# A change to a kernel

A Trainium2 kernel in raw Bass. Each change is traced through the code before it is run; then its result is given, and at the end why.

## The inputs

From the reference program:

~~~python
D_MODEL = 1024
BATCH = 1
SEQ = 256
DEPTH = 2
CHUNK = 64
GDN_HEADS = 4
GDN_DK = 128
GDN_DV = 128
CONV_K = 4
GDN_QK = GDN_HEADS * GDN_DK
GDN_V = GDN_HEADS * GDN_DV
CONV_CH = 2 * GDN_QK + GDN_V
SWA_Q_HEADS = 8
SWA_KV_HEADS = 2
SWA_HEAD_DIM = 64
SWA_Q = SWA_Q_HEADS * SWA_HEAD_DIM
SWA_KV = SWA_KV_HEADS * SWA_HEAD_DIM
WINDOW = 128
WINDOW_CHUNKS = WINDOW // CHUNK
ROT_DIM = SWA_HEAD_DIM // 4
ROPE_THETA = 500000.0
D_FF = 3584
N_EXPERTS = 8
TOP_K = 2
EPS = 1e-6
IN_SPLITS = (GDN_QK, GDN_QK, GDN_V, GDN_V, GDN_HEADS, GDN_HEADS,
             SWA_Q, SWA_KV, SWA_KV, D_MODEL, D_MODEL)
IN_WIDTH = sum(IN_SPLITS)
kernel_name = "hybrid_gdn_swa_moe_block"
~~~

The reference program's inputs, by name, type and shape:

~~~text
x: float32 [1, 256, 1024]
c: float32 [1, 1024]
positions: int32 [1, 256]
ada_w: float32 [2, 1024, 6144]
ada_b: float32 [2, 6144]
norm_mix_w: float32 [2, 1024]
norm_ffn_w: float32 [2, 1024]
w_in: float32 [2, 1024, 4872]
conv_w: float32 [2, 4, 1536]
a_log: float32 [2, 4]
dt_bias: float32 [2, 4]
gdn_norm_w: float32 [2, 128]
sinks: float32 [2, 8]
w_a_out: float32 [2, 512, 1024]
w_b_out: float32 [2, 512, 1024]
w_mix_out: float32 [2, 1024, 1024]
ffn_w_gate: float32 [1, 1024, 3584]
ffn_w_up: float32 [1, 1024, 3584]
ffn_w_down: float32 [1, 3584, 1024]
router_w: float32 [1, 1024, 8]
router_b: float32 [1, 8]
moe_w_gate: float32 [1, 8, 1024, 3584]
moe_w_up: float32 [1, 8, 1024, 3584]
moe_w_down: float32 [1, 8, 3584, 1024]
final_norm_w: float32 [1024]
~~~

## The kernel

This version passes the check below. Parts that the changes do not touch are left out, as marked.

~~~python
import math
from contextlib import ExitStack
import numpy as np
import concourse.bass as bass
from concourse import mybir
F32 = mybir.dt.float32
F32R = mybir.dt.float32r
BF16 = mybir.dt.bfloat16
I32 = mybir.dt.int32
ALU = mybir.AluOpType
ACT = mybir.ActivationFunctionType
AX = mybir.AxisListType
P = 128
# ... lines 14 to 16 left out
ROPE_THETA = 500000.0
def build_program(nc, x, c, positions, ada_w, ada_b, norm_mix_w, norm_ffn_w, w_in, conv_w, a_log,
                  dt_bias, gdn_norm_w, sinks, w_a_out, w_b_out, w_mix_out, ffn_w_gate, ffn_w_up,
                  ffn_w_down, router_w, router_b, moe_w_gate, moe_w_up, moe_w_down, final_norm_w, out):
    D = x.shape[2]
    T = x.shape[1]
    L = ada_w.shape[0]
    KO = D // P
    TB = T // P
# ... lines 26 to 29 left out
    DH = CHUNK
# ... lines 31 to 35 left out
    ROT = DH // 4
    HALF = ROT // 2
# ... lines 38 to 48 left out
    for q in range(NQA):
        for kh in range(2):
            units.append((("ada", 0, q, kh), False))
    ada0 = [("ada", 0, q, kh) for q in range(NQA, NQ) for kh in range(2)]
# ... lines 53 to 75 left out
    ada1 = [("ada", 1, q, kh) for q in range(NQ) for kh in range(2)]
# ... lines 77 to 87 left out
    u_of = {k: n for n, (k, _) in enumerate(units)}
# ... lines 89 to 116 left out
    def unit_dram(key):
        kind, l = key[0], key[1]
        if kind == "ada":
# ... lines 120 to 140 left out
    with ctx:
# ... lines 142 to 149 left out
        xs = sb("xs", [P, TB, D])
# ... lines 151 to 153 left out
        ones = sb("ones", [P, P])
# ... lines 155 to 160 left out
        cols = sb("cols", [P, 2 * P])
# ... lines 162 to 165 left out
        adac = sb("adac", [P, L, 48])
        wsc = sb("wsc", [P, KO])
        eps_c = sb("eps_c", [P, 1])
        one_c = sb("one_c", [P, 1])
# ... lines 170 to 174 left out
        rope = sb("rope", [P, TB, 2, HALF])
# ... lines 176 to 189 left out
        def wk(at, *shape):
            n = int(np.prod(shape))
# ... lines 192 to 197 left out
        m_xn = wk(0, TB, D)
# ... lines 199 to 202 left out
        pos_i = wk(14848, 2 * TB)[:, 0:TB].bitcast(I32)
        ang = wk(14860, 6, TB * 2 * HALF)
        invf = wk(15060, 2 * HALF)
# ... lines 206 to 217 left out
        a_rt = wk(14080, 4, TB * 10 * HALF)
# ... lines 219 to 283 left out
        x_in = sem("x_in")
        setup_in = sem("setup_in")
        setup_b = sem("setup_b")
        zeroed = sem("zeroed")
        consts = sem("consts")
        pool_c = sem("pool_chain")
# ... lines 290 to 294 left out
        rope_pre = sem("rope_angles")
        rope_s = sem("rope_ready")
# ... lines 297 to 373 left out
        y_s = sem("y_ready")
        gtd_s = sem("gate_diag_ready")
        gt_ps = sem("gate_row_in_psum")
        gt_s = sem("gate_row_ready")
        mix_s = sem("mix_added")
        fs_s = sem("ffn_silu")
        fh_s = sem("ffn_hidden")
        fhh_s = sem("ffn_hidden_hi")
        fhl_s = sem("ffn_hidden_lo")
        logit_ps = sem("logits_in_psum")
        lg_s = sem("logits_ready")
        lge_s = sem("logit_exp")
        sel_s = sem("selection_ready")
        pos_ps = sem("positions_in_psum")
        route_s = sem("routing_ready")
        p_s = sem("perm_ready")
        ga_ps = sem("gather_in_psum")
        ga_s = sem("gather_read")
        xgh_s = sem("xg_hi_ready")
        xg_s = sem("xg_ready")
        pw_s = sem("weighted_perm_ready")
        pwt_ps = sem("weighted_perm_turned")
        pwt_s = sem("weighted_perm_T_ready")
        ms_s = sem("expert_silu")
        mh_s = sem("expert_hidden")
        mt_ps = sem("expert_hidden_turned")
        mhh_s = sem("expert_hidden_hi")
        mhl_s = sem("expert_hidden_lo")
        y_c = sem("expert_out_copied")
        cb_ps = sem("combine_in_psum")
        cb_s = sem("combined")
        fin_s = sem("final_rows_ready")
        stored = sem("stored")
        SETUP_IN = 16 * (2 * L + 4)
        SETUP_B = 16 * (7 + TB)
        landed_at, level = [], [0] * RING
        for u, (key, _) in enumerate(units):
            level[u % RING] += 16 * (G if key[0] == "wb" else 1)
            landed_at.append(level[u % RING])
        COL_NM, COL_NF, COL_CONV = 0, L * KO, 2 * L * KO
        COL_AB, COL_C, COL_GN = P, P + L * 48, P + L * 48 + KO
        att_reader = ["a"] * 3 + ["d"] * 6 + ["a"] * 2 + ["d"] * 2 + ["a"] * 4 + ["d"] * 2
        T_SCORE, T_TURN, T_PV = (3, 5), (9, 13), (11, 17)
        NTASK = len(att_reader)
        NATT_A = att_reader.count("a")
        NATT_D = att_reader.count("d")
        def att_freed(eng, l, t):
            r = att_reader[t]
            n = att_reader[:t + 1].count(r) + l * (NATT_A if r == "a" else NATT_D)
            eng.wait_ge(att_a if r == "a" else att_d, n)
# ... lines 424 to 430 stand in the diff
                sp.dma_start(prm_a[COL_NF + l * KO:COL_NF + (l + 1) * KO, :],
                             norm_ffn_w[l].rearrange("(r n) -> r n", n=P)).then_inc(setup_in, 16)
            sp.dma_start(prm_a[COL_CONV:P, :],
                         conv_w.rearrange("l j (t n) -> (l j t) n", n=P)).then_inc(setup_in, 16)
            sp.wait_ge(zeroed, 1)
            sp.dma_start(prm_b[0:L * 48, :],
                         ada_b.rearrange("l (t n) -> (l t) n", n=P)).then_inc(setup_in, 16)
            sp.dma_start(prm_b[L * 48:L * 48 + KO, :],
                         c[0].rearrange("(r n) -> r n", n=P)).then_inc(setup_in, 16)
            sp.dma_start(prm_b[L * 48 + KO:L * 48 + KO + L, :], gdn_norm_w).then_inc(setup_in, 16)
            def load(u):
                key = units[u][0]
                if u >= RING:
                    sp.wait_ge(taken, u - RING + 1)
                if key[0] == "wb":
                    dst = ring[:, u % RING, :].rearrange("p (k n) -> p k n", k=4)
                    for g in range(G):
                        src = w_b_out[key[1], g * J * DH:(g + 1) * J * DH,
                                      key[2] * 512:(key[2] + 1) * 512]
                        ins = sp.dma_start(dst[g * DH:(g + 1) * DH],
                                           src.rearrange("(j d) n -> d j n", d=DH))
                        ins.then_inc(landed[u % RING], 16)
                else:
                    src, k = unit_dram(key)
                    dst = ring[:, u % RING, :].rearrange("p (k n) -> p k n", k=k)
# ... lines 456 to 461 stand in the diff
            sp.dma_start(head_rows[:, 0:L * H],
                         a_log.rearrange("l h -> (l h)").partition_broadcast(P)).then_inc(setup_b, 16)
            sp.dma_start(head_rows[:, L * H:2 * L * H],
                         dt_bias.rearrange("l h -> (l h)").partition_broadcast(P)).then_inc(setup_b, 16)
            sp.dma_start(sink_rows[:].rearrange("p l h -> p (l h)"),
                         sinks.rearrange("l h -> (l h)").partition_broadcast(P)).then_inc(setup_b, 16)
            sp.dma_start(w_ba[:, 0],
                         k_rows(w_in[0, :, C_BA:C_BA + 8])).then_inc(setup_b, 16)
            sp.dma_start(w_ba[:, 1],
                         k_rows(w_in[1, :, C_BA:C_BA + 8])).then_inc(setup_b, 16)
            sp.dma_start(w_router[:],
                         k_rows(router_w[0])).then_inc(setup_b, 16)
            sp.dma_start(rb_row[:], router_b[0].partition_broadcast(P)).then_inc(setup_b, 16)
            for u in range(RING, U0):
                load(u)
            def expert_loads(item, e):
                for n, (kind, fc, half) in enumerate(moe_units):
                    sp.wait_ge(taken, U0 + n - RING + 1 + item * MU)
                    slot = n % RING
                    if kind == "d":
                        src = moe_w_down[0, e, fc * 512 + half * 256:fc * 512 + (half + 1) * 256, :]
                        k = 2
                    else:
                        w = moe_w_gate if kind == "g" else moe_w_up
                        src = w[0, e, half * 512:(half + 1) * 512, fc * 512:(fc + 1) * 512]
                        k = 4
                    sp.dma_start(ring[:, slot, :].rearrange("p (k n) -> p k n", k=k),
                                 k_rows(src)).then_inc(landed[slot], 16)
            with sp.Fori(0, E) as e:
                expert_loads(e, e)
            sp.wait_ge(route_s, 1)
            n_items = sp.value_load(meta[0:1, 0:1], min_val=E, max_val=E + 3)
            with sp.If(n_items > E):
                with sp.Fori(E, n_items) as item:
                    e = sp.value_load(meta[0:1, bass.ds(item - (E - 1), 1)], min_val=0, max_val=E - 1)
                    expert_loads(item, e)
            sp.dma_start(fw_row[:], final_norm_w.partition_broadcast(P)).then_inc(fin_s, 16)
            sp.wait_ge(out_s, 1)
            sp.dma_start(out[0].rearrange("(b p) d -> p b d", p=P), e_acc[:]).then_inc(stored, 16)
            sp.wait_ge(stored, 16)
        @block.gpsimd
        def _(pool):
            n_chain = [0]
            def link(ins):
                n_chain[0] += 1
                ins.then_inc(pool_c, 1)
                pool.wait_ge(pool_c, n_chain[0])
            def keep(view, pattern, base, mult, op=ALU.is_ge, fill=0.0):
                link(pool.affine_select(out=view, in_=view, compare_op=op, fill=fill, base=base,
                                        pattern=pattern, channel_multiplier=mult))
            pool.memset(prm_b, 0.0).then_inc(zeroed, 1)
            pool.memset(eps_c[:], EPS)
            pool.memset(one_c[:], 1.0)
            link(pool.memset(pick[:], 0.0))
            pool.memset(pick[:, NQ - 1:NQ], 1.0)
            link(pool.memset(ones[:], 1.0))
            link(pool.memset(ident[:], 0.0))
            pool.affine_select(out=ident[:], in_=ident[:], compare_op=ALU.not_equal, fill=1.0, base=0,
                               pattern=[[-1, P]], channel_multiplier=1).then_inc(consts, 1)
            for i in range(HALF):
                for k in range(2):
                    link(pool.memset(invf[:, k * HALF + i:k * HALF + i + 1],
                                     float(np.float32(ROPE_THETA) ** np.float32(-2.0 * i / ROT))))
            pool.tensor_copy(one_c[:], ones[:, 0:1]).then_inc(consts, 1)
            for m, base, cm, step in ((incl_blk, 0, -1, 1), (after_blk, -1, 1, -1), (before_blk, -1, -1, 1)):
                link(pool.memset(m[:], 1.0))
                keep(m[:], [[step, P]], base, cm)
                v = m[:].rearrange("p (b n) -> p b n", n=CHUNK)
                keep(v, [[-CHUNK, P // CHUNK], [0, CHUNK]], 0, 1)
                keep(v, [[CHUNK, P // CHUNK], [0, CHUNK]], CHUNK - 1, -1)
            for lev in range(7):
                w = 1 << (lev % 6)
                link(pool.memset(lev_f[:], 0.0))
                v = lev_f[:].rearrange("p (b n) -> p b n", n=2 * w)
                lo_half = v[:, :, 0:w] if lev < 6 else v[:, :, w:2 * w]
                link(pool.memset(lo_half, 1.0))
                nb = P // (2 * w)
                first = w if lev < 6 else 0
                keep(lo_half, [[-2 * w, nb], [0, w]], -first, 1)
                keep(lo_half, [[2 * w, nb], [0, w]], first + w - 1, -1)
                link(pool.tensor_copy(lev_mask[:, lev, :], lev_f[:]))
            link(pool.memset(am0[:], 0.0))
            link(pool.memset(am0[0:CHUNK, CHUNK:2 * CHUNK], NEG))
            link(pool.memset(am1[:], 0.0))
            link(pool.memset(am1[0:CHUNK, 0:CHUNK], NEG))
            link(pool.memset(am1[0:CHUNK, 3 * CHUNK:4 * CHUNK], NEG))
            pool.memset(am1[CHUNK:P, 0:2 * CHUNK], NEG).then_inc(consts, 1)
            pool.wait_ge(consts, 3)
            pool.wait_ge(rope_s, 1)
            for l in range(L):
                pool.wait_ge(sw_s, 6 * (l + 1))
                cs = [rope[:, :, i, :].unsqueeze(2).to_broadcast([P, TB, 10, HALF]) for i in range(2)]
                x1, x2 = a_qk[:, :, :, 0:HALF], a_qk[:, :, :, HALF:ROT]
                pr = [a_rt[:, i, :].rearrange("p (t h e) -> p t h e", t=TB, h=10) for i in range(4)]
                pool.tensor_tensor(pr[0], x1, cs[1], ALU.mult)
                pool.tensor_tensor(pr[1], x2, cs[0], ALU.mult)
                pool.tensor_tensor(pr[2], x2, cs[1], ALU.mult)
                link(pool.tensor_tensor(pr[3], x1, cs[0], ALU.mult))
                pool.tensor_tensor(x1, pr[0], pr[1], ALU.subtract)
                pool.tensor_tensor(x2, pr[2], pr[3], ALU.add).then_inc(rot_s, 1)
            pool.wait_ge(mix_s, 4 * L)
            for t in (e_acc, e_y, slot_of, wt_of):
                pool.memset(t[:], 0.0)
            pool.memset(e_pwT[:], 0.0).then_inc(pwt_s, 1)
            link(pool.memset(upper[:], 1.0))
            pool.affine_select(out=upper[:], in_=upper[:], compare_op=ALU.is_ge, fill=0.0, base=-1,
                               pattern=[[1, P]], channel_multiplier=-1).then_inc(upper_s, 1)
        @block.scalar
        def _(act):
            n_chain = [0]
            def link(ins):
                n_chain[0] += 1
                ins.then_inc(act_c, 1)
                act.wait_ge(act_c, n_chain[0])
            done = [0]
            def hi(n, u_wait, ring_slot, buf, free):
                act.wait_ge(landed[ring_slot], u_wait)
                if free is not None:
                    act.wait_ge(split_used, free)
                act.copy(w_hi[buf][:], ring[:, ring_slot, :]).then_inc(hi_ready, 1)
            def ahead(key, by=1):
                upto = min(s_of[key] + by, S0 - 1)
                while done[0] <= upto:
                    s = done[0]
                    u = u_of[split_keys[s]]
                    hi(s, landed_at[u], u % RING, buf_of[s], free_at[s])
                    done[0] += 1
            def product(key, by=1):
                ahead(key, by)
                act.wait_ge(split_used, s_of[key] + 1)
            def ada_copy(n, bank):
                act.wait_ge(ada_sum, n)
                act.copy(ada_rows[0:NQ, :], ps[bank][0:NQ, :]).then_inc(ada_row, 1)
            def norm(m, tmp, ready):
                act.activation(stat[:, 15:16], one_c[:], ACT.Sqrt)
                for tb in range(TB):
                    act.wait_ge(*ready[tb])
                    act.activation(tmp[:, tb * 4:(tb + 1) * 4, :].rearrange("p a b -> p (a b)"), xs[:, tb, :],
                                   ACT.Square, accum_out=stat[:, tb:tb + 1]).then_inc(ssq, 1)
                act.wait_ge(ssq, 2 * m + 2)
                act.activation(stat[:, 2:4], stat[:, 0:2], ACT.Sqrt, bias=eps_c[:, 0:1],
                               scale=1.0 / D).then_inc(rstd_s, 1)
            def h_high(m, tmp):
                for kp in range(4):
                    act.wait_ge(hmod, 4 * m + kp + 1)
# ... lines 607 to 614 stand in the diff
                    ada_copy(1, 0)
                h_high(2 * l, m_tmp)
                def silu_of(j):
                    act.wait_ge(conv_s, 6 * l + j + 1)
                    act.activation(qkv[:, 2 * j:2 * j + 2, :], cv[j % 2], ACT.Silu).then_inc(qkv_s, 1)
                    if j < 4:
                        act.wait_ge(qkv_s, 8 * l + j + 1)
                        if j >= 2:
                            act.wait_ge(l2_ps, 4 * l + j - 1)
                        act.activation(sq[j % 2], qkv[:, 2 * j:2 * j + 2, :].rearrange("p a b -> p (a b)"),
                                       ACT.Square).then_inc(sq_s, 1)
                for j in range(6):
                    product(("qkvz", l, j))
                    if j >= 2:
                        act.wait_ge(conv_s, 6 * l + j - 1)
# ... lines 630 to 635 stand in the diff
                    act.activation(qkv[:, 2 * j:2 * j + 2, :].rearrange("p a b -> p (a b)"), ps[j % 2][:],
                                   ACT.Silu).then_inc(qkv_s, 1)
                product(("swq", l, 1))
                for tb in range(TB):
                    act.copy(a_qk[:, tb, 0:NQH, :].rearrange("p (j g) d -> p g j d", g=G),
                             ps[2 + tb][:].rearrange("p (g j d) -> p g j d", g=G, j=J)).then_inc(sw_s, 1)
                product(("swkv", l), 0)
                for tb in range(TB):
                    act.copy(a_qk[:, tb, NQH:NQH + G, :],
                             ps[tb][:, 0:P].rearrange("p (g d) -> p g d", g=G)).then_inc(sw_s, 1)
                    act.copy(a_v[:, tb, :], ps[tb][:, P:2 * P]).then_inc(sw_s, 1)
                for j in range(4):
                    act.wait_ge(l2_ps, 4 * l + j + 1)
                    act.activation(rinv[:, 2 * j:2 * j + 2, :].rearrange("p a b -> p (a b)"), ps[4 + j][:],
                                   ACT.Ln, bias=eps_c[:, 0:1]).then_inc(ln_s, 1)
                act.wait_ge(ln_s, 4 * (l + 1))
                act.activation(rinv, rinv, ACT.Exp, scale=-0.5).then_inc(rinv_s, 1)
                act.wait_ge(beta_a, l + 1)
                act.activation(gb[:, 0], ba[:, :, 0:H], ACT.Exp, scale=-1.0)
                link(act.activation(gb[:, 4], gb[:, 3], ACT.Exp, scale=-1.0))
                if l == 0:
                    act.activation(head_rows[:, 2 * L * H:3 * L * H], head_rows[:, 0:L * H], ACT.Exp)
                act.activation(gb[:, 4], gb[:, 4], ACT.Ln, bias=one_c[:, 0:1]).then_inc(beta_e, 1)
                def att(t):
                    act.wait_ge(att_ps, NTASK * l + t + 1)
                for t in (0, 1):
                    att(t)
                    act.copy(a_qT[:, 2 * t:2 * t + 2, :].rearrange("p a b -> p (a b)"),
                             ps[t % 4][:]).then_inc(att_a, 1)
                att(2)
                act.copy(a_kT, ps[2][:, 0:T]).then_inc(att_a, 1)
                for tb in range(TB):
                    act.wait_ge(mx_s, TB * l + tb + 1)
                    act.activation(smax[:, tb, 3, :], smax[:, tb, 3, :], ACT.Exp)
                    for h in range(NQH):
                        ins = act.activation(a_s[tb][:, h, :], a_s[tb][:, h, :], ACT.Exp,
                                             bias=smax[:, tb, 0, h:h + 1], accum_out=smax[:, tb, 2, h:h + 1])
                    ins.then_inc(pe_s, 1)
                def turned_p(tb):
                    for n in range(2 * (tb + 1)):
                        t = T_TURN[tb] + n
                        att(t)
                        act.copy(a_pt[:, 4 * n:4 * n + 4, :].rearrange("p a b -> p (a b)"),
                                 ps[t % 4][:]).then_inc(att_a, 1)
                def out_high(tb):
                    for g in range(G):
                        t = T_PV[tb] + g
                        att(t)
                        rows = slice(g * DH, (g + 1) * DH)
                        act.copy(ob_hi[rows, :, tb * P:(tb + 1) * P],
                                 ps[t % 4][rows, :].rearrange("p (j q) -> p j q", j=J)).then_inc(obh_s, 1)
# ... lines 687 to 739 left out
                if l == 0:
                    norm(1, f_tmp, [(mix_s, 3 + tb) for tb in range(TB)])
# ... lines 742 to 760 left out
            norm(3, e_tmp, [(mix_s, 4 * L - 1 + tb) for tb in range(TB)])
# ... lines 762 to 765 left out
            act.copy(stat[:, 9:10], one_c[:]).then_inc(ms_s, 1)
# ... lines 767 to 799 left out
            norm(4, e_tmp, [(xf_s, TB + tb + 1) for tb in range(TB)])
        @block.tensor
        def _(pe):
# ... lines 803 to 810 left out
            def parts(key, k):
                pe.wait_ge(taken, u_of[key] + 1)
# ... lines 813 to 815 left out
            def ada_piece(l, q, bank, first, last):
                pe.wait_ge(taken, u_of[("ada", l, q, 1)] + 1)
# ... lines 818 to 845 left out
            def gate_row(n, dg, banks):
                pe.wait_ge(gtd_s, n)
                for k in range(2):
                    ins = pe.matmul(ps[banks[k]][:], ones[:],
                                    dg[:, 4 * k:4 * k + 4, :].rearrange("p a b -> p (a b)"), start=True, stop=True)
                ins.then_inc(gt_ps, 1)
            pe.wait_ge(consts, 1)
# ... lines 853 to 855 left out
            for l in range(L):
# ... lines 857 to 861 left out
                turn_x(2 * l, m_xn)
# ... lines 863 to 867 left out
                def l2(j):
                    pe.wait_ge(sq_s, 4 * l + j + 1)
                    pe.matmul(ps[4 + j][:], ones[:], sq[j % 2], start=True, stop=True).then_inc(l2_ps, 1)
# ... lines 871 to 922 left out
                def scores(tb):
                    keys, per = P * (tb + 1), 4 // (tb + 1)
                    for n in range(NQH // per):
                        t = T_SCORE[tb] + n
                        b = step(t)
                        for m in range(per):
                            h = n * per + m
                            g, j = divmod(h, J)
# ... lines 931 to 934 left out
                def turn_p(tb):
                    pe.wait_ge(pn_s, TB * l + tb + 1)
                    for n in range(2 * (tb + 1)):
                        b = step(T_TURN[tb] + n)
                        for m in range(4):
                            h, kb = divmod(4 * n + m, tb + 1)
# ... lines 941 to 959 left out
                spread(ones[:], g_rows[0], 4)
                spread(ones[:], g_rows[2], 6)
                turn_p(0)
                pe.wait_ge(kb_s, 2 * (l + 1))
                spread(ones[:], g_rows[1], 4)
# ... lines 965 to 1022 left out
                for n in range(NCH):
                    tb, par = divmod(n, 2)
# ... lines 1025 to 1072 left out
                for n in range(2):
                    ins = pe.matmul(ps[4 + n][:], ones[:], o_sq[:, 2 * n:2 * n + 2, :].rearrange("p a b -> p (a b)"),
# ... lines 1075 to 1127 left out
            pe.matmul(ps[3][:, 0:P], ones[:], upper[:], start=True, stop=True).then_inc(logit_ps, 1)
# ... lines 1129 to 1140 left out
            pe.matmul(ps[5][:, E:2 * E], ones[:], sel[0], start=True, stop=False).then_inc(cb_ps, 1)
            pe.matmul(ps[5][:, E:2 * E], upper[:], sel[1], start=False, stop=True)
            pe.matmul(ps[5][:, 2 * E:3 * E], ones[:], sel[0], start=True, stop=False)
            pe.matmul(ps[5][:, 2 * E:3 * E], ones[:], sel[1], start=False, stop=True).then_inc(pos_ps, 1)
# ... lines 1145 to 1152 left out
            def combine(i, k):
                tb, hf = divmod(k, 2)
# ... lines 1155 to 1220 left out
        def _(dve):
            n_chain = [0]
            def mark(ins):
                n_chain[0] += 1
                ins.then_inc(dve_c, 1)
                return n_chain[0]
            def link(ins):
                dve.wait_ge(dve_c, mark(ins))
            def f32(t):
                return t.bitcast(F32)
            def wide(ap, shape, axis):
                return ap.unsqueeze(axis).to_broadcast(shape)
            done = [0]
            def take(u):
                key = units[u][0]
                if key[0] != "ada":
                    s = s_of[key]
                    dve.wait_ge(hi_ready, s + 1)
                    dve.tensor_tensor(w_lo[buf_of[s]][:], ring[:, u % RING, :], f32(w_hi[buf_of[s]][:]),
                                      ALU.subtract).then_inc(taken, 1)
                    return
                l, q, kh = key[1:]
                n = NQ * l + q
                acc = ada_acc[:, n % 2, :]
                dve.wait_ge(landed[u % RING], landed_at[u])
                if kh == 0 and n >= 2:
                    dve.wait_ge(ada_used, n - 1 - (n - 2 >= NQA - 1) - (n - 2 >= NQ - 1))
                    if n - 2 == NQA - 1:
                        dve.wait_ge(ada_sum, 1)
                    if n - 2 == NQ - 1:
                        dve.wait_ge(ada_sum, 2)
                if kh == 1:
                    dve.wait_ge(taken, u_of[("ada", l, q, 0)] + 1)
                w = ring[:, u % RING, :].rearrange("p (k n) -> p k n", k=4)
                for kk in range(4):
                    ck = c_silu[:, 4 * kh + kk:4 * kh + kk + 1]
                    if kh == 0 and kk == 0:
                        ins = dve.tensor_scalar(acc, w[:, kk, :], ck, None, ALU.mult)
                    else:
                        ins = dve.scalar_tensor_tensor(acc, w[:, kk, :], ck, acc, ALU.mult, ALU.add)
                    if kk < 3:
                        link(ins)
                    else:
                        ins.then_inc(taken, 1)
            def take_upto(u):
                while done[0] <= u:
                    take(done[0])
                    done[0] += 1
            def ahead(key, by=1):
                take_upto(u_of[split_keys[min(s_of[key] + by, S0 - 1)]])
            def product(key, by=1):
# ... lines 1272 to 1281 stand in the diff
                    dve.tensor_scalar(xn[:, tb, :], xs[:, tb, :], stat[:, 4 + tb:5 + tb], None,
# ... lines 1283 to 1288 stand in the diff
                    dve.tensor_tensor(hT_lo[:, two, :], tmp[:, two, :], f32(hT_hi[:, two, :]),
                                      ALU.subtract).then_inc(h_s, 1)
                for kp in range(4):
                    dve.wait_ge(xnT, 4 * m + kp + 1)
                    for k in range(2):
                        ko = 2 * kp + k
                        sh = 3 * which * KO + ko
                        ins = dve.tensor_scalar(tmp[:, ko, :], ps[4 + kp][:, k * T:(k + 1) * T], wsc[:, ko:ko + 1],
                                                adac[:, l, sh:sh + 1], ALU.mult, ALU.add)
                    ins.then_inc(hmod, 1)
                    if kp and parts:
                        low(kp - 1)
                if parts:
                    low(3)
            def gate_diag(n, l, v, dg):
                dve.tensor_tensor(dg, wide(ident[:], [P, KO, P], 1),
                                  wide(adac[:, l, v * KO:(v + 1) * KO], [P, KO, P], 2), ALU.mult).then_inc(gtd_s, 1)
            def gate_copy(n, gt, banks):
                dve.wait_ge(gt_ps, n)
                for k in range(2):
                    ins = dve.tensor_copy(gt[:, k * 512:(k + 1) * 512], ps[banks[k]][:])
                ins.then_inc(gt_s, 1)
# ... lines 1311 to 1351 stand in the diff
                link(dve.memset(raw[1][:, :, 0:PAD], 0.0))
                for j in range(6):
                    ahead(("qkvz", l, j), 1)
# ... lines 1355 to 1360 stand in the diff
                        dve.wait_ge(ba_s, l + 1)
                        link(dve.tensor_tensor(gb[:, 2], ba[:, :, H:2 * H],
                                               wide(head_rows[:, (L + l) * H:(L + l + 1) * H], [P, TB, H], 1), ALU.add))
                        dve.scalar_tensor_tensor(gb[:, 3], gb[:, 2], -1.0, gb[:, 2], ALU.mult,
                                                 ALU.max).then_inc(beta_a, 1)
                    dve.wait_ge(raw_s, 6 * l + j + 1)
                    if j >= 2:
                        dve.wait_ge(qkv_s, 8 * l + j - 1)
                    at = [0, 0]
                    for tap in range(CTAPS):
                        for t in range(2):
                            cc = COL_CONV + l * CTAPS * 12 + tap * 12 + 2 * j + t
                            src = raw[j % 2][:, t, tap:tap + T]
                            if tap == 0:
                                ins = dve.tensor_scalar(cv[j % 2][:, t, :], src, cols[:, cc:cc + 1], None, ALU.mult)
                            else:
                                dve.wait_ge(dve_c, at[t])
                                ins = dve.scalar_tensor_tensor(cv[j % 2][:, t, :], src, cols[:, cc:cc + 1],
                                                               cv[j % 2][:, t, :], ALU.mult, ALU.add)
                            if tap == CTAPS - 1 and t == 1:
                                ins.then_inc(conv_s, 1)
                            else:
                                at[t] = mark(ins)
                ahead(("swkv", l), 0)
                dve.wait_ge(rinv_s, l + 1)
                dve.scalar_tensor_tensor(qT, qT, float(DK) ** -0.5, rinv[:, 0:4, :], ALU.mult, ALU.mult)
                dve.tensor_tensor(kT, kT, rinv[:, 4:8, :], ALU.mult).then_inc(qkn_s, 1)
                dve.wait_ge(beta_e, l + 1)
                link(dve.tensor_scalar(gb[:, 0], gb[:, 0], 1.0, None, ALU.add))
                dve.reciprocal(gb[:, 1], gb[:, 0])
                link(dve.scalar_tensor_tensor(gb[:, 2], gb[:, 2], 0.0, gb[:, 4], ALU.max, ALU.add))
                link(dve.scalar_tensor_tensor(gb[:, 5], gb[:, 2], -1.0,
                                              wide(head_rows[:, (2 * L + l) * H:(2 * L + l + 1) * H], [P, TB, H], 1),
                                              ALU.mult, ALU.mult))
                dve.wait_ge(rot_s, l + 1)
                dve.wait_ge(qkn_s, l + 1)
                for rows, mask, src in ((g_rows[0], ident, 1), (g_rows[1], after_blk, 5), (g_rows[2], incl_blk, 5)):
                    for tb in range(TB):
                        ins = dve.tensor_tensor(rows[:, tb, :].rearrange("p (h c) -> p h c", h=H),
                                                wide(mask[:], [P, H, P], 1),
                                                wide(gb[:, src, tb, :], [P, H, P], 2), ALU.mult)
                ins.then_inc(grow_s, 1)
                def evacuate(tb):
                    keys, per = P * (tb + 1), 4 // (tb + 1)
                    am, sm = (am0, am1)[tb], smax[:, tb]
                    for n in range(NQH // per):
                        t = T_SCORE[tb] + n
                        dve.wait_ge(att_ps, NTASK * l + t + 1)
                        dve.scalar_tensor_tensor(a_s[tb][:, n * per:(n + 1) * per, :],
                                                 ps[t % 4][:].rearrange("p (h k) -> p h k", h=per), float(DH) ** -0.5,
                                                 wide(am[:], [P, per, keys], 1), ALU.mult, ALU.add).then_inc(att_d, 1)
# ... lines 1412 to 1416 left out
                def divide(tb):
                    sm = smax[:, tb]
                    dve.wait_ge(pe_s, TB * l + tb + 1)
                    link(dve.tensor_tensor(sm[:, 1, :], sm[:, 2, :], sm[:, 3, :], ALU.add))
# ... lines 1421 to 1440 left out
                if l == 0:
                    take_upto(u_of[("ada", 0, 4, 1)])
                out_low(0)
                if l == 0:
                    take_upto(u_of[("ada", 0, 5, 0)])
                out_low(1)
                if l == 0:
                    take_upto(u_of[("ada", 0, 5, 1)])
# ... lines 1449 to 1491 left out
                for n in range(NCH):
                    tb, par = divmod(n, 2)
# ... lines 1494 to 1499 left out
                    if n < NCH - 1:
# ... lines 1501 to 1504 left out
                        else:
                            dve.wait_ge(st_s, 3 * l + n)
                            for h in range(H):
                                ins = dve.scalar_tensor_tensor(state[:, h, :], state[:, h, :], egl[:, h, n:n + 1],
                                                               ps[6][:, h * P:(h + 1) * P], ALU.mult, ALU.add)
# ... lines 1510 to 1527 left out
                gn = cols[:, COL_GN + l:COL_GN + l + 1]
# ... lines 1529 to 1536 left out
                for cc in range(2):
# ... lines 1538 to 1542 left out
                    dve.tensor_tensor(y_sum[:, half, :], y_sum[:, half, :], y_tmp, ALU.add).then_inc(y_sum_s, 1)
# ... lines 1544 to 1547 left out
                for cc in range(2):
# ... lines 1549 to 1554 left out
                    for tb in range(TB):
                        dve.wait_ge(dve_c, at[tb])
                        dve.tensor_tensor(xs[:, tb, cs], xs[:, tb, cs], m_xt[:, 2 * cc + tb, :],
                                          ALU.add).then_inc(mix_s, 1)
# ... lines 1559 to 1561 left out
                if l == 0:
                    norm(1, f_xn)
# ... lines 1564 to 1580 left out
                    for tb in range(TB):
# ... lines 1582 to 1586 left out
                        ins = dve.tensor_tensor(xs[:, tb, :], xs[:, tb, :], f_xn[:, tb, :], ALU.add)
# ... lines 1588 to 1590 left out
            norm(3, e_xn)
# ... lines 1592 to 1595 left out
            link(dve.tensor_scalar(rsm[:, 0, :], ps[3][:, 0:E], -1.0, float(E), ALU.mult, ALU.add))
# ... lines 1597 to 1599 left out
            link(dve.tensor_tensor(lg[:, 0], ps[2][:, 0:TB * E].rearrange("p (t e) -> p t e", t=TB),
                                   wide(rb_row[:], by_tok, 1), ALU.add))
# ... lines 1602 to 1609 left out
            link(dve.scalar_tensor_tensor(lg[:, 3], lg[:, 2], NEG, lg[:, 0], ALU.mult, ALU.add))
            first_max(lg[:, 3], top2, lg[:, 4])
            dve.tensor_tensor(lg[:, 6], lg[:, 2], lg[:, 4], ALU.add).then_inc(sel_s, 1)
            dve.tensor_tensor(lg[:, 8, :, 0:1], top2, top1, ALU.subtract).then_inc(lg_s, 1)
            dve.wait_ge(lge_s, 1)
            link(dve.tensor_scalar(lg[:, 9, :, 0:1], lg[:, 8, :, 0:1], 1.0, None, ALU.add))
# ... lines 1616 to 1620 left out
            link(dve.tensor_tensor(wt_of[:, :, 0:E], lg[:, 1], lg[:, 3], ALU.add))
            dve.wait_ge(sel_s, 1)
            dve.wait_ge(pos_ps, 1)
            link(dve.scalar_tensor_tensor(lg[:, 1], ps[5][:, 0:TB * E].rearrange("p (t e) -> p t e", t=TB), 1.0,
                                          lg[:, 6], ALU.add, ALU.mult))
            link(dve.tensor_scalar(slot_of[:, :, 0:E], lg[:, 1], -1.0, None, ALU.add))
# ... lines 1627 to 1640 left out
            def gathered(piece, n):
                dve.wait_ge(ga_ps, n)
                for k in range(4):
                    ko = 4 * piece + k
                    ins = dve.tensor_scalar(e_xf[:, ko, :], ps[5][:, k * P:(k + 1) * P], wsc[:, ko:ko + 1],
                                            adac[:, 1, 3 * KO + ko:3 * KO + ko + 1], ALU.mult, ALU.add)
# ... lines 1647 to 1650 left out
            def combined(i, k):
                tb, hf = divmod(k, 2)
                cs = slice(hf * 512, (hf + 1) * 512)
                dve.wait_ge(cb_ps, 4 * i + (k + 2))
                dve.tensor_tensor(e_acc[:, tb, cs], e_acc[:, tb, cs], ps[5][:], ALU.add).then_inc(cb_s, 1)
# ... lines 1656 to 1659 left out
            link(dve.tensor_scalar(rsm[:, 2, :], rsm[:, 1, :], float(P), None, ALU.is_gt))
            link(dve.memset(rsm[:, 3, :], 0.0))
            for e in range(E - 1):
                link(dve.tensor_tensor(rsm[:, 3, e + 1:e + 2], rsm[:, 3, e:e + 1], rsm[:, 2, e:e + 1], ALU.add))
            link(dve.scalar_tensor_tensor(metaf[:, 0:1], rsm[:, 3, E - 1:E], float(E), rsm[:, 2, E - 1:E],
                                          ALU.add, ALU.add))
            gathered(0, 1)
            for j in range(3):
                one = rsm[:, 4 + j, :]
                link(dve.scalar_tensor_tensor(one, rsm[:, 3, :], float(j), rsm[:, 2, :], ALU.is_equal, ALU.mult))
                link(dve.tensor_tensor(rsm[:, 7 + j, :], one, slots[:, 0:E], ALU.mult))
                link(dve.tensor_reduce(metaf[:, 1 + j:2 + j], rsm[:, 7 + j, :], AX.X, ALU.add))
# ... lines 1672 to 1674 left out
            for j in range(3):
                one = rsm[:, 4 + j, :]
                link(dve.scalar_tensor_tensor(lg[:, 1], slot_of[:, :, 0:E], -float(P), wide(one, by_tok, 1),
                                              ALU.add, ALU.mult))
                link(dve.tensor_reduce(slot_of[:, :, E + j:E + j + 1], lg[:, 1], AX.X, ALU.add))
                link(dve.tensor_tensor(lg[:, 3], wt_of[:, :, 0:E], wide(one, by_tok, 1), ALU.mult))
                link(dve.tensor_reduce(wt_of[:, :, E + j:E + j + 1], lg[:, 3], AX.X, ALU.add))
# ... lines 1682 to 1728 left out
            for tb in range(TB):
                dve.wait_ge(dve_c, at[tb])
                dve.tensor_tensor(xs[:, tb, :], xs[:, tb, :], e_acc[:, tb, :], ALU.add).then_inc(xf_s, 1)
# ... lines 1732 to 1735 left out
            for tb in range(TB):
                ins = dve.scalar_tensor_tensor(e_acc[:, tb, :], xs[:, tb, :], stat[:, 4 + tb:5 + tb], fw_row[:],
# ... lines 1738 to 1742 left out
def kernel(**inputs):
# ... lines 1744 to 1747 left out
    for name in INPUTS:
        a = np.ascontiguousarray(inputs[name])
# ... lines 1750 to 1757 left out
~~~

## The check

Each version is built for the chip and then run in the instruction-level simulator with its race detector on. The run must end, and the outputs must be finite and agree with the reference within bounds. A version can fail by a data race, a semaphore race, a deadlock, NaN or inf, wrong values, a read of memory that it has not written, or a refusal by the build. The simulator fills memory that was never written with NaN and refuses most reads of bytes that still belong to an earlier tile.

## Change 1, to the kernel above

~~~diff
--- before.py
+++ after.py
@@ -424,7 +424,6 @@
         block = ctx.enter_context(nc.Block())
         @block.sync
         def _(sp):
-            sp.dma_start(xs[:], x[0].rearrange("(b p) d -> p b d", p=P)).then_inc(x_in, 16)
             for l in range(L):
                 sp.dma_start(prm_a[COL_NM + l * KO:COL_NM + (l + 1) * KO, :],
                              norm_mix_w[l].rearrange("(r n) -> r n", n=P)).then_inc(setup_in, 16)
@@ -456,6 +455,8 @@
                     sp.dma_start(dst, src).then_inc(landed[u % RING], 16)
             for u in range(RING):
                 load(u)
+                if u == 2:
+                    sp.dma_start(xs[:], x[0].rearrange("(b p) d -> p b d", p=P)).then_inc(x_in, 16)
             for tb in range(TB):
                 sp.dma_start(pos_i[:, tb:tb + 1],
                              positions[0, tb * P:(tb + 1) * P].unsqueeze(1)).then_inc(setup_b, 16)
@@ -607,8 +608,6 @@
                     act.copy(hT_hi[:, 2 * kp:2 * kp + 2, :], tmp[:, 2 * kp:2 * kp + 2, :]).then_inc(h_hi_s, 1)
             act.wait_ge(cols_s, 1)
             act.activation(c_silu[:], cols[:, COL_C:COL_C + KO], ACT.Silu).then_inc(csil, 1)
-            act.wait_ge(rope_pre, 1)
-            act.activation(rope[:].rearrange("p t k e -> p (t k e)"), ang[:, 5, :], ACT.Sin).then_inc(rope_s, 1)
             for l in range(L):
                 norm(2 * l, f_tmp if l else m_tmp, [(xf_s, tb + 1) if l else (x_in, 16) for tb in range(TB)])
                 if l == 0:
@@ -630,6 +629,10 @@
                     act.copy(raw[j % 2][:, :, PAD:], ps[j % 2][:].rearrange("p (a b) -> p a b", a=2)).then_inc(raw_s, 1)
                     if j:
                         silu_of(j - 1)
+                    if l == 0 and j == 3:
+                        act.wait_ge(rope_pre, 1)
+                        act.activation(rope[:].rearrange("p t k e -> p (t k e)"), ang[:, 5, :],
+                                       ACT.Sin).then_inc(rope_s, 1)
                 silu_of(5)
                 for j in (6, 7):
                     product(("qkvz", l, j))
@@ -1272,10 +1275,6 @@
                 ahead(key, by)
                 dve.wait_ge(split_used, s_of[key] + 1)
             def norm(m, xn):
-                l, which = divmod(m, 2)
-                w_at = (COL_NF if which else COL_NM) + l * KO
-                link(dve.scalar_tensor_tensor(wsc[:], adac[:, l, (1 + 3 * which) * KO:(2 + 3 * which) * KO], 1.0,
-                                              cols[:, w_at:w_at + KO], ALU.add, ALU.mult))
                 dve.wait_ge(rstd_s, m + 1)
                 link(dve.reciprocal(stat[:, 4:6], stat[:, 2:4]))
                 for tb in range(TB):
@@ -1283,6 +1282,9 @@
                                       ALU.mult).then_inc(xn_s, 1)
             def modulate(m, tmp, parts=True):
                 l, which = divmod(m, 2)
+                w_at = (COL_NF if which else COL_NM) + l * KO
+                link(dve.scalar_tensor_tensor(wsc[:], adac[:, l, (1 + 3 * which) * KO:(2 + 3 * which) * KO], 1.0,
+                                              cols[:, w_at:w_at + KO], ALU.add, ALU.mult))
                 def low(kp):
                     dve.wait_ge(h_hi_s, 4 * m + kp + 1)
                     two = slice(2 * kp, 2 * kp + 2)
@@ -1311,41 +1313,45 @@
                 dve.wait_ge(gt_s, n)
             dve.wait_ge(prm_t, 1)
             dve.tensor_copy(cols[:], ps[0][:, 0:2 * P]).then_inc(cols_s, 1)
-            dve.wait_ge(setup_b, SETUP_B)
-            dve.wait_ge(consts, 2)
-            link(dve.tensor_copy(ang[:, 4, 0:TB], pos_i))
-            for tb in range(TB):
-                ins = dve.tensor_scalar(ang[:, 0, tb * ROT:(tb + 1) * ROT], invf, ang[:, 4, tb:tb + 1], None, ALU.mult)
-            link(ins)
-            link(dve.tensor_scalar(ang[:, 1, :], ang[:, 0, :], 1.0 / (2 * math.pi), None, ALU.mult))
-            cosines = ang[:, 1, :].rearrange("p (t k e) -> p t k e", t=TB, k=2)[:, :, 1, :]
-            link(dve.tensor_scalar(cosines, cosines, 0.25, None, ALU.add))
-            magic = 1.5 * 2.0 ** 23
-            link(dve.tensor_scalar(ang[:, 2, :], ang[:, 1, :], magic, None, ALU.add))
-            link(dve.tensor_scalar(ang[:, 2, :], ang[:, 2, :], -magic, None, ALU.add))
-            c1 = 6.28125
-            c2 = float(np.frombuffer((np.frombuffer(np.float32(2 * math.pi - c1).tobytes(), np.uint32)
-                                      & np.uint32(0xFFFFF000)).tobytes(), np.float32)[0])
-            c3 = 2 * math.pi - c1 - c2
-            for cpart in (c1, c2, c3):
-                link(dve.scalar_tensor_tensor(ang[:, 0, :], ang[:, 2, :], -cpart, ang[:, 0, :], ALU.mult, ALU.add))
-            cosines = ang[:, 0, :].rearrange("p (t k e) -> p t k e", t=TB, k=2)[:, :, 1, :]
-            link(dve.tensor_scalar(cosines, cosines, math.pi / 2, None, ALU.add))
-            dve.tensor_scalar(ang[:, 5, :], ang[:, 0, :], 3.1415925, -3.1415925, ALU.min,
-                              ALU.max).then_inc(rope_pre, 1)
             dve.wait_ge(csil, 1)
+            def rotary_angles():
+                dve.wait_ge(setup_b, SETUP_B)
+                dve.wait_ge(consts, 2)
+                link(dve.tensor_copy(ang[:, 4, 0:TB], pos_i))
+                for tb in range(TB):
+                    ins = dve.tensor_scalar(ang[:, 0, tb * ROT:(tb + 1) * ROT], invf, ang[:, 4, tb:tb + 1], None, ALU.mult)
+                link(ins)
+                link(dve.tensor_scalar(ang[:, 1, :], ang[:, 0, :], 1.0 / (2 * math.pi), None, ALU.mult))
+                cosines = ang[:, 1, :].rearrange("p (t k e) -> p t k e", t=TB, k=2)[:, :, 1, :]
+                link(dve.tensor_scalar(cosines, cosines, 0.25, None, ALU.add))
+                magic = 1.5 * 2.0 ** 23
+                link(dve.tensor_scalar(ang[:, 2, :], ang[:, 1, :], magic, None, ALU.add))
+                link(dve.tensor_scalar(ang[:, 2, :], ang[:, 2, :], -magic, None, ALU.add))
+                c1 = 6.28125
+                c2 = float(np.frombuffer((np.frombuffer(np.float32(2 * math.pi - c1).tobytes(), np.uint32)
+                                          & np.uint32(0xFFFFF000)).tobytes(), np.float32)[0])
+                c3 = 2 * math.pi - c1 - c2
+                for cpart in (c1, c2, c3):
+                    link(dve.scalar_tensor_tensor(ang[:, 0, :], ang[:, 2, :], -cpart, ang[:, 0, :], ALU.mult, ALU.add))
+                cosines = ang[:, 0, :].rearrange("p (t k e) -> p t k e", t=TB, k=2)[:, :, 1, :]
+                link(dve.tensor_scalar(cosines, cosines, math.pi / 2, None, ALU.add))
+                dve.tensor_scalar(ang[:, 5, :], ang[:, 0, :], 3.1415925, -3.1415925, ALU.min,
+                                  ALU.max).then_inc(rope_pre, 1)
             def ada_columns(n, l, bank, q0, q1):
                 dve.wait_ge(ada_ps, n)
                 dve.tensor_tensor(adac[:, l, 4 * q0:4 * q1].rearrange("p (q t) -> p q t", t=4),
                                   ps[bank][:, 0:48].rearrange("p (t q) -> p q t", t=4)[:, q0:q1],
                                   cols[:, COL_AB + 48 * l + 4 * q0:COL_AB + 48 * l + 4 * q1]
                                   .rearrange("p (q t) -> p q t", t=4), ALU.add).then_inc(ada_s, 1)
+            take_upto(u_of[("ada", 0, 1, 1)])
+            norm(0, m_xn)
             take_upto(u_of[("ada", 0, NQA - 1, 1)])
             for l in range(L):
                 if l == 0:
                     ada_columns(1, 0, 0, 0, NQA)
                     dve.wait_ge(ada_s, 1)
-                norm(2 * l, m_xn)
+                if l:
+                    norm(2 * l, m_xn)
                 modulate(2 * l, m_tmp)
                 ahead(("qkvz", l, 0), 1)
                 dve.memset(raw[0][:, :, 0:PAD], 0.0)
@@ -1355,6 +1361,8 @@
                     if j == 0:
                         dve.wait_ge(bar_ps, l + 1)
                         dve.tensor_copy(ba_rows[0:2 * H, :], ps[2][0:2 * H, 0:T]).then_inc(bar_s, 1)
+                    if l == 0 and j == 1:
+                        rotary_angles()
                     if j == 2:
                         dve.wait_ge(ba_ps, l + 1)
                         dve.tensor_copy(ba[:].rearrange("p t n -> p (t n)"), ps[2][:, 0:16]).then_inc(ba_s, 1)
~~~

### Trace

1. Hunks in order.
 - SP: the load of `xs` (`x_in` += 16) leaves the queue's head and goes after `load(2)`.
 - ACT: `wait_ge(rope_pre, 1)` and the Sin into `rope` (`rope_s`) leave the place before the `l` loop.
 - ACT: the same pair reappears in the qkvz loop at `l == 0 and j == 3`.
 - DVE `norm`: the `wsc` computation (reads `adac`, `cols`) leaves.
 - DVE `modulate`: the `wsc` computation enters.
 - DVE setup: the angle block, with `wait_ge(setup_b, SETUP_B)` and `wait_ge(consts, 2)`, becomes `rotary_angles()`. `norm(0, m_xn)` moves to after `take_upto(u_of[("ada", 0, 1, 1)])`, and the call at the loop's head is kept for `l = 1` only.
 - DVE conv loop: `rotary_angles()` is called at `l == 0, j == 1`.

2. SP hunk. The first `RING` loads do not wait on `taken`, because `if u >= RING` guards that wait. `xs` is therefore issued with no dependence on `taken`, provided `RING` exceeds 2 (its value is left out). The consumer is still `act.wait_ge(*ready[tb])` with `(x_in, 16)`, a single DMA on its own semaphore, and the full 16 means that all data landed. `setup_in` still totals 2L + 4 = 8 DMAs, 128, which equals `SETUP_IN`. Nothing goes wrong here.

3. Does the early `norm(0, m_xn)` on DVE deadlock? DVE takes units 0 to 3 (q 0 and 1, kh 0 and 1), which wait for `landed` and DVE's own increments only, since n < 2 skips `ada_used`. It then waits `rstd_s >= 1`. ACT needs `cols_s`, given earlier by DVE, then `x_in` and `ssq >= 2`, both reachable. ACT's `ada_copy(1, 0)` comes after its norm and DVE's later takes follow, so no cycle forms. `csil`, which the takes need for `c_silu`, is still awaited before them.

4. `wsc` in `modulate`. For m = 0, `adac` is written by `ada_columns(1, 0, 0, 0, NQA)`, then `dve.wait_ge(ada_s, 1)`, then `modulate` reads it. With the early norm the old position would have read it too soon, and the move answers that. The computation is under `link`, so the reads of `wsc` after it are ordered. For m = 3, `gathered` reads `wsc`; the call that would set it is in lines 1592 to 1595, left out.

5. Angles at j = 1. DVE reaches `rotary_angles()` after its j = 0 convolution, which needed `raw_s >= 1`. ACT gives that before its own j = 3. ACT waits `rope_pre` at j = 3, after `silu_of(2)`. DVE needs only `setup_b` and `consts` 2 inside the block. `setup_b` DMAs are issued before any load that waits on `taken`. There is no cycle. Pool waits `rope_s` before its rotation, and its `sw_s` wait would come later still. The angle columns sit at 14860 to 15051 and `invf` at 15060 to 15075. `a_rt` ends at 14719 and `m_xn` at 2047. The other work buffers live at that time are left out.

6. Waits that moved with the block: `setup_b`. `head_rows` is read by DVE at j = 2, after the j = 1 call, and by ACT after `beta_a`, which follows that read. Both are covered. The PE read of `w_ba` is in left-out lines and gives no finding.

7. The other wait that moved: `consts >= 2`. Which ACT reads leaned on it through `rope_pre`? Pool writes `one_c` twice:
 - `pool.memset(one_c[:], 1.0)`, before the first `consts` increment;
 - `pool.tensor_copy(one_c[:], ones[:, 0:1]).then_inc(consts, 1)`, after the 16 linked `invf` memsets. This is the second increment.

 ACT's `norm` begins with `act.activation(stat[:, 15:16], one_c[:], ACT.Sqrt)`. It comes before `act.wait_ge(*ready[tb])`, so even the `x_in` wait does not precede it.

8. Before the change the chain was: Pool copy into `one_c`, `consts` = 2, DVE `wait_ge(consts, 2)`, `rope_pre`, ACT `wait_ge(rope_pre, 1)`, then the `one_c` read. After the change, ACT's waits before that read are only `act.wait_ge(cols_s, 1)`. `cols_s` comes from DVE after `wait_ge(prm_t, 1)`, and `prm_t` comes from PE after `pe.wait_ge(consts, 1)`. That chain reaches the first increment, attached to the `ident` select. It says nothing of the 16 memsets and the copy behind it.

9. Could another path close it? PE lines 853 to 855 are left out. They lie between `wait_ge(consts, 1)` and the layer loop and would have to hold a wait for 2; no printed line shows one. The DVE `cols` copy has only `prm_t` before it. The `csil` increment runs from ACT to DVE, the wrong direction. Engines are independent and ordered only through semaphores, as the Trainium skill's architecture page states, so Pool's copy and ACT's read are unordered. Both touch all of `one_c`, [P, 1]. The value is 1.0 either way, so numbers would not suffer, yet the conflict is a write against a read with no order.

10. Other ACT reads of early Pool data: `eps_c` as a bias in `norm` is set before `consts` 1 and is not rewritten. `one_c` in the `beta` Ln comes after `beta_a`, hence after `rotary_angles()`, and is ordered.

11. Weighing. Deadlock, `wsc` order and value faults close on the printed lines. What stands is `one_c`: Pool's second write against the Sqrt warm-up read in `norm(0)`, whose only ordering was the removed `rope_pre` wait. It exists on every schedule as a missing edge. The remaining doubt is in the left-out PE and buffer lines. The forecast is a data race.

Verdict before the run: it fails with a data race (chance of passing: 13 in 100).

### Result

The version failed with a data race.

~~~text
RaceCondition: Single-core race (core 0)
READ(one_c) without proper synchronization with prior op WRITE(one_c) which is Pool instruction #30, but this READ is only synchronized with Pool instructions through #13.
Prior Instruction I-999 :  PL TensorCopy wait:S[pool_chain]>=19 out=[dt.float32@one_c_set:[[1, 128], [1, 1]]] in=[dt.float32@ones_set:[[128, 128], [1, 1]]]  update:S[consts]++1
Current Instruction I-1136 : ACT Activation out=[dt.float32@stat_set+15:[[16, 128], [1, 1]]] in=[dt.float32@one_c_set:[[1, 128], [1, 1]], 0, 1, 0] func=ActivationFunctionType.Sqrt 
~~~

## Trying a fix

Steps 7 and 8 found it. I-999, Pool instruction #30, is the `one_c` copy carrying `consts` = 2; I-1136 is the Sqrt opening `norm(0)`, synchronized only through Pool #13. ACT needs its own wait for 2 before the layer loop, leaving the Sin late.

~~~diff
--- before.py
+++ after.py
@@ -609,4 +609,5 @@
             act.wait_ge(cols_s, 1)
             act.activation(c_silu[:], cols[:, COL_C:COL_C + KO], ACT.Silu).then_inc(csil, 1)
+            act.wait_ge(consts, 2)
             for l in range(L):
                 norm(2 * l, f_tmp if l else m_tmp, [(xf_s, tb + 1) if l else (x_in, 16) for tb in range(TB)])
~~~

The wait puts Pool's copy before every `norm` on ACT. Pool reaches `consts` = 2 without needing ACT, so no cycle forms, and the third increment follows the two counted ones in Pool's order. `csil` is issued before the wait. The remaining risk is a hidden fault on left-out lines: PE's read of `w_ba` may have leaned on DVE's early `setup_b` wait, or `ang` may overlap a buffer live at j = 1. Chance of passing: 74 in 100.

The patched version passed the check.

The pass confirms that the added `act.wait_ge(consts, 2)` orders the Sqrt after Pool's copy; the patched version was not run on a chip. The patch cures the fault and keeps every move of the change, and gives up the overlap of ACT's first `norm` with Pool's 16 `invf` memsets. The wait could also stand directly before the Sqrt in `norm`. The forecast's doubts about `w_ba` and `ang` were guesses at left-out lines; this check showed neither.

## Why change 1 failed

The rule that decides the case is the message's: a read must be ordered after every earlier write of the same bytes, whatever value is written. The Trainium skill's architecture page adds that engines synchronize only through semaphores.

Before the change, ACT waited for `rope_pre`, which DVE raised after `dve.wait_ge(consts, 2)`, before it read `one_c`.

By the code a chip would get the right value: the memset already left 1.0 and the copy writes 1.0 again, so only the checker objects (not run).

The trace in hindsight. The forecast was right. Steps 7 and 8 decided it: they found both writes of `one_c`, the removed path through `rope_pre`, and the remaining path that reaches only `consts` 1.

Step 9 rested on left-out PE lines; "through #13" settles that no wait on ACT's path to the read covers the copy. Steps 4, 5 and 6 left open the `wsc` call for m = 3, buffers living beside the angles, and the PE read of `w_ba`. The patched version keeps those moves, which settles them for this check.

To carry over. When a wait moves later on an engine, list every read and write that it alone ordered, through the whole semaphore chain behind it, including reads of constants that another engine writes a second time with the same value.
